# A change to a kernel

A Trainium2 kernel in Tile for eight cores. Each change is traced through the code before it is run; then its result is given, and at the end why.

## The inputs

From the reference program:

~~~python
D_MODEL = 1024
BATCH = 1
SEQ = 512
DEPTH = 2
GRID_W = 64
CTX_LEN = 256
N_MIXERS = 4
NORM_EPS = 1e-6
ROPE_THETA = 10000.0
HEAD_DIM = 64
BLOCK = 128
NEG_INF = -1e30
DIFF_HEADS = D_MODEL // (2 * HEAD_DIM)
DIFF_V_DIM = 2 * HEAD_DIM
DIFF_QK_WIDTH = 2 * DIFF_HEADS * HEAD_DIM
DIFF_V_WIDTH = DIFF_HEADS * DIFF_V_DIM
SHORT_CONV_W = 3
WIN_Q_HEADS = D_MODEL // HEAD_DIM
WIN_KV_HEADS = 4
WIN_GROUP = WIN_Q_HEADS // WIN_KV_HEADS
WINDOW = 128
SPAN = BLOCK + 2 * WINDOW
CONF_CONV_W = 31
D_FF = -(-(8 * D_MODEL) // (3 * 256)) * 256
kernel_name = "hybrid_interleaved_diffusion_block"
_drawn_inputs = setup_float32
def setup_float32(seed: int = 0) -> dict:
    key = jax.random.key(0)
    keys = iter(jax.random.split(key, 48))
    def nrm(shape, std):
        return jax.random.normal(next(keys), shape, jnp.float32) * std
    def gain(shape):
        return 1.0 + nrm(shape, 0.05)
    d = D_MODEL
    n_a, n_b, n_c, n_d = (_n_layers_of(k) for k in range(N_MIXERS))
    return {
        "x": nrm((BATCH, SEQ, d), 1.0),
        "c": nrm((BATCH, d), 1.0),
        "ctx": nrm((BATCH, CTX_LEN, d), 1.0),
        "c_ctx": nrm((d,), 1.0),
        "ada_w": nrm((DEPTH, d, 6 * d), 0.5 * d ** -0.5),
        "ada_b": nrm((DEPTH, 6 * d), 0.02),
        "norm1": gain((DEPTH, d)),
        "norm2": gain((DEPTH, d)),
        "ffn_w_gate_up": nrm((DEPTH, d, 2 * D_FF), d ** -0.5),
        "ffn_w_down": nrm((DEPTH, D_FF, d), D_FF ** -0.5),
        "diff_w_qkv": nrm((n_a, d, 2 * DIFF_QK_WIDTH + DIFF_V_WIDTH), d ** -0.5),
        "diff_w_o": nrm((n_a, DIFF_V_WIDTH, d), DIFF_V_WIDTH ** -0.5),
        "diff_q_norm": gain((n_a, HEAD_DIM)),
        "diff_k_norm": gain((n_a, HEAD_DIM)),
        "diff_lam_q1": nrm((n_a, HEAD_DIM), 0.1),
        "diff_lam_k1": nrm((n_a, HEAD_DIM), 0.1),
        "diff_lam_q2": nrm((n_a, HEAD_DIM), 0.1),
        "diff_lam_k2": nrm((n_a, HEAD_DIM), 0.1),
        "diff_subln": gain((n_a, DIFF_V_DIM)),
        "sc_w_in": nrm((n_b, d, 3 * d), d ** -0.5),
        "sc_conv_w": nrm((n_b, SHORT_CONV_W, d), SHORT_CONV_W ** -0.5),
        "sc_w_out": nrm((n_b, d, d), d ** -0.5),
        "win_w_qkv": nrm((n_c, d, (WIN_Q_HEADS + 2 * WIN_KV_HEADS) * HEAD_DIM), d ** -0.5),
        "win_w_o": nrm((n_c, d, d), d ** -0.5),
        "win_q_norm": gain((n_c, HEAD_DIM)),
        "win_k_norm": gain((n_c, HEAD_DIM)),
        "win_sink": nrm((n_c, WIN_Q_HEADS), 0.5),
        "cf_w_pw1": nrm((n_d, d, 2 * d), d ** -0.5),
        "cf_b_pw1": nrm((n_d, 2 * d), 0.01),
        "cf_dw_w": nrm((n_d, CONF_CONV_W, d), CONF_CONV_W ** -0.5),
        "cf_dw_b": nrm((n_d, d), 0.01),
        "cf_ln_g": gain((n_d, d)),
        "cf_ln_b": nrm((n_d, d), 0.01),
        "cf_w_pw2": nrm((n_d, d, d), d ** -0.5),
        "cf_b_pw2": nrm((n_d, d), 0.01),
    }
def setup_float32(seed=0):
    import zlib
    import numpy as np
    out = dict(_drawn_inputs(seed))
    spreads = {}
    factors = {'diff_q_norm': 8.0,
     'diff_k_norm': 8.0,
     'diff_lam_q1': 200.0,
     'diff_lam_k1': 3.383,
     'diff_lam_q2': 3.51,
     'diff_subln': 4.124,
     'norm2': 3.703}
    for name, (base, spread) in spreads.items():
        noise = np.random.default_rng([zlib.crc32(name.encode()), seed]).standard_normal(out[name].shape)
        drawn = base * np.exp(spread * noise) if base else spread * noise
        out[name] = jnp.asarray(drawn.astype(out[name].dtype))
    for name, factor in factors.items():
        out[name] = (out[name] * factor).astype(out[name].dtype)
    return out
def setup_inputs():
    return {k: jnp.asarray(v).astype(jnp.bfloat16) for k, v in setup_float32(0).items()}
~~~

## The kernel

This version passes the check below.

~~~python
from contextlib import ExitStack
import math
import numpy as np
import ml_dtypes
import concourse.bass as bass
from concourse import mybir
BF = mybir.dt.bfloat16
F32 = mybir.dt.float32
HF = mybir.dt.float16
ACT = mybir.ActivationFunctionType
ALU = mybir.AluOpType
AX = mybir.AxisListType
ENG = mybir.EngineType
NOSYNC = mybir.DependencyInfo(mybir.DependencyClass.NoSync, mybir.DependencyReason.DATA)
SYNC = mybir.DependencyInfo(mybir.DependencyClass.Sync, mybir.DependencyReason.DATA)
P = 128
NC = 8
GROUPS = [list(range(NC))]
EPS = 1e-6
LAM_INIT = 0.2
TAB_LE = "natural_log_exp_and_others"
TAB_SILU = "silu_and_others"
def input_shard_spec():
    return {"ffn_w_down": (None, ("core_a", "core_b", "hbm"), None)}
def _const_tables():
    m = np.zeros((P, 4, P), np.float32)
    m[:, 0] = np.eye(P)
    for i in range(P):
        if ((i % 64) // 16) % 2 == 0:
            m[i + 16, 1, i] = -1.0
        else:
            m[i - 16, 1, i] = 1.0
    m[:64, 2, :64] = 1.0
    m[64:, 2, 64:] = 1.0
    m[:, 3] = 1.0
    inv = 10000.0 ** (-np.arange(16, dtype=np.float64) / 16)
    ang = np.zeros((P, 64))
    for p in range(P):
        ang[p] = np.arange(64) * inv[p % 16]
    cs = np.stack([np.cos(ang), np.sin(ang)], axis=1).astype(np.float32)
    return m.astype(ml_dtypes.bfloat16), cs
def kernel(tc, ins, outs):
    with tc.manual_schedule(engines={ENG.PE, ENG.Activation, ENG.DVE}):
        _body(tc, ins, outs)
def _body(tc, ins, outs):
    nc = tc.nc
    out = outs[0]
    cm_np, ct_np = _const_tables()
    cm_d = nc.inline_tensor(cm_np, name="constmats")
    ct_d = nc.inline_tensor(ct_np, name="ropetab")
    es = ExitStack()
    sb = es.enter_context(tc.sbuf_pool(name="sb", bufs=1))
    pgs_ = [tc.psum_pool(name="pg", bufs=2)]
    pg = pgs_[0].__enter__()
    sp_cm = tc.sbuf_pool(name="sp", bufs=1)
    pools = [sp_cm.__enter__()]
    def T(shape, dt, name):
        return pools[0].tile(shape, dt, name=name, tag=name)
    def K(shape, dt, name):
        return sb.tile(shape, dt, name=name)
    def after(inst, prev, kind=NOSYNC):
        tc.add_manual_dep(inst.ins, prev.ins.name, kind, reason="order")
    gates = {}
    def gate(name, inst):
        for l in gates.get(name, ()):
            after(l, inst, SYNC)
    queue = []
    def ld(dst, src, win=None, lim=3):
        l = nc.sync.dma_start(out=dst, in_=src)
        if queue:
            after(l, queue[-1])
        if len(queue) >= lim:
            after(l, queue[-lim], SYNC)
        queue.append(l)
        if win:
            gates.setdefault(win, []).append(l)
        return l
    def kp(src):
        return src.rearrange("(k p) c -> p k c", p=P)
    xa = T([P, 6, 1024], BF, "xa")
    own = T([96, 1024], BF, "own")
    cm = K([P, 4, P], BF, "cm")
    ada0 = T([P, 8, 256], BF, "ada0")
    cr = T([16, P], BF, "cr")
    va = T([112, P], BF, "va")
    vb = T([21, P], BF, "vb")
    ct = T([P, 2, 64], F32, "ct")
    wqkv = T([P, 8, 384], BF, "wqkv")
    W = ins["diff_w_qkv"][0]
    xsrc = ins["x"][0].rearrange("(a p) c -> p a c", p=P)
    csrc = ins["ctx"][0].rearrange("(a p) c -> p a c", p=P)
    nc.sync.dma_start(out=cm[:], in_=cm_d[:])
    pid = nc.sync.partition_id()
    nc.scalar.dma_start(out=cr[0:8], in_=ins["c"][0].rearrange("(k p) -> k p", p=P))
    nc.scalar.dma_start(out=cr[8:16], in_=ins["c_ctx"][:].rearrange("(k p) -> k p", p=P))
    nc.scalar.dma_start(out=xa[:, 0:1, :], in_=xsrc[:, 0:1, :])
    nc.scalar.preload_act_table_set(TAB_LE)
    nc.scalar.dma_start(out=xa[:, 1:2, :], in_=xsrc[:, 1:2, :])
    nc.scalar.dma_start(out=ct[:], in_=ct_d[:])
    ld(own[0:64], ins["x"][0, bass.ds(pid * 64, 64), :], lim=99)
    ld(own[64:96], ins["ctx"][0, bass.ds(pid * 32, 32), :], lim=99)
    ld(ada0[:], kp(ins["ada_w"][0][:, bass.ds(pid * 256, 256)]), lim=99)
    nc.gpsimd.dma_start(out=va[0:16], in_=ins["norm1"].rearrange("l (k p) -> (l k) p", p=P))
    nc.gpsimd.dma_start(out=va[16:112], in_=ins["ada_b"].rearrange("l (k p) -> (l k) p", p=P))
    nc.gpsimd.dma_start(out=vb[0:16], in_=ins["norm2"].rearrange("l (k p) -> (l k) p", p=P))
    nc.gpsimd.dma_start(out=vb[16:17], in_=ins["diff_subln"][:])
    nc.gpsimd.dma_start(out=vb[17:18].rearrange("o (a c) -> o a c", a=2), in_=ins["diff_q_norm"][0:1, :].unsqueeze(1).broadcast_to([1, 2, 64]))
    nc.gpsimd.dma_start(out=vb[18:19].rearrange("o (a c) -> o a c", a=2), in_=ins["diff_k_norm"][0:1, :].unsqueeze(1).broadcast_to([1, 2, 64]))
    for j, n in enumerate(("diff_lam_q1", "diff_lam_q2", "diff_lam_k1", "diff_lam_k2")):
        nc.gpsimd.dma_start(out=vb[19 + j // 2:20 + j // 2, 64 * (j % 2):64 * (j % 2) + 64], in_=ins[n][0:1, :])
    for i in (2, 3):
        ld(xa[:, i:i + 1, :], xsrc[:, i:i + 1, :], lim=99)
    for i in range(2):
        ld(xa[:, 4 + i:5 + i, :], csrc[:, i:i + 1, :])
    def qk_cols(j):
        for m in range(2):
            c0 = (1 - j) * 128 + 64 * m
            ld(wqkv[:, :, c0:c0 + 64], kp(W[:, bass.ds(pid * 64 + (j * 1024 + m * 512), 64)]), lim=4)
    qk_cols(1)
    qk_cols(0)
    ld(wqkv[:, :, 256:384], kp(W[:, bass.ds(pid * 128 + 2048, 128)]), lim=4)
    vc = T([3, P], BF, "vc")
    ld(vc[:], ins["sc_conv_w"][0][:, bass.ds(pid * P, P)])
    ada1a = T([P, 8, 512], BF, "ada1a")
    for h in range(4):
        ld(ada1a[:, 2 * h:2 * h + 2, :], kp(ins["ada_w"][0][256 * h:256 * h + 256, bass.ds(pid * 512 + 2048, 512)]))
    wo = K([P, 8, 1024], BF, "wo")
    for h in range(8):
        ld(wo[:, h:h + 1, :], kp(ins["diff_w_o"][0][h * P:(h + 1) * P, :]))
    wgu, wd = [], []
    def load_gu(l, win=None):
        g = wgu[l]
        for j in range(4):
            for q in range(2):
                ld(g[:, 2 * j:2 * j + 2, q * 352:(q + 1) * 352],
                   kp(ins["ffn_w_gate_up"][l][256 * j:256 * j + 256, bass.ds(pid * 352 + q * 2816, 352)]), win)
    def load_d(l, win=None):
        for j in range(3):
            w = 96 if j == 2 else 128
            ld(wd[l][0:w, j, :], ins["ffn_w_down"][l][j * P:j * P + w, :], win)
    for l in range(2):
        wgu.append(K([P, 8, 704], BF, f"wgu{l}"))
        wd.append(K([P, 3, 1024], BF, f"wd{l}"))
    load_gu(0)
    ada1b = K([P, 8, 768], BF, "ada1b")
    for h in range(4):
        ld(ada1b[:, 2 * h:2 * h + 2, :], kp(ins["ada_w"][1][256 * h:256 * h + 256, bass.ds(pid * 768, 768)]))
    load_d(0)
    win = K([P, 8, 384], BF, "win")
    for q in range(2):
        for j in range(3):
            ld(win[:, 4 * q:4 * q + 4, j * 128:(j + 1) * 128], kp(ins["sc_w_in"][0][512 * q:512 * q + 512, bass.ds(pid * 128 + j * 1024, 128)]),
               "A" if (q, j) in ((1, 1), (1, 2)) else None)
    wout = K([P, 8, 1024], BF, "wout")
    for h in range(8):
        ld(wout[:, h:h + 1, :], kp(ins["sc_w_out"][0][h * P:(h + 1) * P, :]), "A")
    load_gu(1, "A")
    load_d(1, "B")
    ident, perm, bones, ones = (cm[:, j, :] for j in range(4))
    epst = K([P, 2], F32, "epst")
    nc.vector.memset(epst[:, 0:1], EPS)
    nc.vector.memset(epst[:, 1:2], -math.log(8.0))
    zz = K([P, 512], BF, "zz")
    nc.vector.memset(zz[:], 0.0)
    wp = [None]
    def warm(n, w=512, pw=None):
        if pw is None:
            pw = wp[0].tile([P, 512], F32, name="pw", tag="bk")
        for _ in range(n):
            nc.tensor.matmul(pw[:, 0:w], lhsT=zz[:, 0:P], rhs=zz[:, 0:w], start=True, stop=True)
    def gather(dst, src, pat="R p f -> S p R f"):
        with tc.collective(replica_groups=GROUPS, shared_outs=[dst], sems=1) as cc:
            (s,) = cc.sems
            inc = cc.remote_dma_broadcast_einops(dst, src, remote_sem=s, repeat=pat)
            cc.wait_inc(s, inc, acquire=[dst])
            return cc.last_trigger
    with tc.psum_pool(name="pa", bufs=4) as pa:
        wp[0] = pa
        def bank(name, dt=F32, shape=None, pool=None):
            return (pool or pa).tile(shape or [P, 512], dt, name=name, tag="bk")
        warm(3)
        cs = T([P, 2, 8, 64], F32, "cs")
        exps = []
        for p0 in (0, 32, 64, 96):
            sl = slice(p0, p0 + 32)
            if p0 % 64 == 0:
                src = ct[sl, :, 0:8].unsqueeze(3).broadcast_to([32, 2, 8, 64])
            else:
                src = ct[sl].unsqueeze(2).broadcast_to([32, 2, 8, 64])
            exps.append((cs[sl], src))
        cos, sin = (cs[:, j].rearrange("p r c -> p (r c)") for j in range(2))
        xT = T([P, 8, 512], BF, "xT")
        xcT = T([P, 8, 256], HF, "xcT")
        mA_s = T([P, 4], F32, "mA_s")
        rw_s = T([3, 96], HF, "rw_s")
        rwg = T([3, 8, 96], HF, "rwg")
        mA = T([P, 8, 4], F32, "mA")
        ew = T([3, P], BF, "ew")
        sel = T([3, 1], BF, "sel")
        e2 = T([96, 3], HF, "e2")
        br = [T([3, P], HF, f"br{j}") for j in range(3)]
        nc.vector.memset(ew[:], 64.0 * EPS)
        nc.vector.memset(ew[0:2], 0.0)
        nc.vector.memset(sel[:], 0.0)
        nc.vector.memset(sel[0:2], 1.0)
        nc.vector.memset(e2[:], 0.0)
        for t in br:
            nc.vector.memset(t[:], 0.0)
        pvc = bank("pvc", BF, [P, 1024])
        nc.tensor.transpose(pvc[:, 0:16], cr[:], ident[0:16, 0:16])
        e16 = T([P, 16], F32, "e16")
        nc.scalar.activation(e16[:], pvc[:, 0:16], ACT.Exp, scale=-1.0)
        nc.vector.tensor_scalar(out=e16[:], in0=e16[:], scalar1=1.0, scalar2=None, op0=ALU.add)
        nc.vector.reciprocal(e16[:], e16[:])
        cT = T([P, 2, 8], HF, "cT")
        nc.vector.tensor_tensor(out=cT[:].rearrange("p a k -> p (a k)"), in0=pvc[:, 0:16], in1=e16[:], op=ALU.mult)
        def flip(i, eng):
            px = bank("px", BF, [P, 8, P])
            for k in range(8):
                nc.tensor.transpose(px[:, k, :], xa[:, i, k * P:(k + 1) * P], ident)
            eng(xT[:, :, i * P:(i + 1) * P], px[:])
        flip(0, nc.vector.tensor_copy)
        flip(1, nc.vector.tensor_copy)
        warm(1)
        ss = T([96, 2], F32, "ss")
        junk = T([96, 1024], BF, "junk")
        nc.scalar.activation(junk[:], own[:], ACT.Square, accum_out=ss[:, 0:1])
        nc.scalar.activation(ss[:, 0:1], ss[:, 0:1], ACT.Ln, bias=epst[0:96, 0:1], scale=1.0 / 1024)
        nc.scalar.activation(e2[0:64, 0:1], ss[0:64, 0:1], ACT.Exp, scale=0.5)
        nc.scalar.activation(e2[64:96, 1:2], ss[64:96, 0:1], ACT.Exp, scale=0.5)
        nc.scalar.activation(e2[:, 2:3], ss[:, 0:1], ACT.Exp, scale=1.0)
        prow = bank("prow")
        nc.tensor.matmul(prow[0:3, 0:96], lhsT=e2[:], rhs=ident[0:96, 0:96], start=True, stop=True)
        nc.scalar.copy(rw_s[:], prow[0:3, 0:96])
        pm = bank("pm")
        for j in range(2):
            for k in range(8):
                nc.tensor.matmul(pm[:, 2 * j:2 * j + 2], lhsT=ada0[:, k, j * 128:(j + 1) * 128], rhs=cT[:, :, k],
                                 start=(k == 0), stop=(k == 7))
        nc.vector.tensor_copy(mA_s[:], pm[:, 0:4])
        warm(1)
        with tc.collective(replica_groups=GROUPS, shared_outs=[mA[:], rwg[:]], sems=2) as cc:
            for j, (dst, src) in enumerate(((mA, mA_s), (rwg, rw_s))):
                inc = cc.remote_dma_broadcast_einops(dst[:], src[:], remote_sem=cc.sems[j], repeat="R p f -> S p R f")
                cc.wait_inc(cc.sems[j], inc, acquire=[dst[:]])
        pv = bank("pv", BF, [P, 1024])
        nc.tensor.transpose(pv[:, 0:112], va[:], ident[0:112, 0:112])
        vaT = K([P, 112], F32, "vaT")
        nc.vector.tensor_copy(vaT[:], pv[:, 0:112])
        n1T, abT = vaT[:, 0:16], vaT[:, 16:112]
        for dst, src in exps:
            nc.gpsimd.tensor_copy(dst, src)
        warm(1)
        flip(2, nc.scalar.copy)
        flip(3, nc.vector.tensor_copy)
        warm(1)
        mAv = mA[:, :, 0:4].rearrange("p r (j c) -> p r j c", c=2)
        sh1 = T([P, 4, 2, 2], HF, "sh1")
        S1 = T([P, 4, 2, 2], F32, "S1")
        def ab(src):
            return src.rearrange("p (r j) -> p r j", j=2).unsqueeze(3).broadcast_to([P, 4, 2, 2])
        nc.vector.tensor_tensor(out=S1[:], in0=mAv[:, 4:8], in1=ab(abT[:, 8:16]), op=ALU.add)
        nc.vector.scalar_tensor_tensor(out=S1[:], in0=S1[:], scalar=1.0, in1=ab(n1T[:, 0:8]), op0=ALU.add, op1=ALU.mult)
        nc.vector.tensor_tensor(out=sh1[:], in0=mAv[:, 0:4], in1=ab(abT[:, 0:8]), op=ALU.add)
        for h in range(2):
            px = bank("px", BF, [P, 4, 256])
            for k in range(4):
                for i in range(2):
                    nc.tensor.transpose(px[:, k, i * P:(i + 1) * P], xa[:, 4 + i, (4 * h + k) * P:(4 * h + k + 1) * P], ident)
            for k in range(4 * h, 4 * h + 4):
                S = S1[:, k // 2, k % 2, 1:2]
                if h:
                    nc.scalar.activation(xcT[:, k, :], px[:, k % 4, :], ACT.Copy, scale=S)
                else:
                    nc.vector.tensor_scalar(out=xcT[:, k, :], in0=px[:, k % 4, :], scalar1=S, scalar2=None, op0=ALU.mult)
        pv2 = bank("pv2", BF, [P, 1024])
        nc.tensor.transpose(pv2[:, 0:21], vb[:], ident[0:21, 0:21])
        vbT = K([P, 21], F32, "vbT")
        nc.vector.tensor_copy(vbT[:], pv2[:, 0:21])
        vcT = K([P, 3], F32, "vcT")
        n2T = vbT[:, 0:16]
        subT, qnT, knT, cwT = vbT[:, 16:17], vbT[:, 17:18], vbT[:, 18:19], vcT[:]
        warm(2)
        Wl = T([P, 8, 384], HF, "Wl")
        def fold(eng, dst, lo, k, c):
            S = S1[:, k // 2, k % 2, c:c + 1]
            if eng is nc.scalar:
                nc.scalar.activation(dst, wqkv[:, k, lo:lo + 128], ACT.Copy, scale=S)
            else:
                eng.tensor_scalar(out=dst, in0=wqkv[:, k, lo:lo + 128], scalar1=S, scalar2=None, op0=ALU.mult)
        kT = T([P, 768], HF, "kT")
        qTs = [T([P, 256], HF, "qTa"), T([P, 256], HF, "qTb")]
        def kstep(pq, w, c0, k, src, n=512, lo=0):
            nc.tensor.matmul(pq[:, 0:n], lhsT=w[:, k, c0:c0 + 128], rhs=src[:, k, lo:lo + n], start=(k == 0), stop=False)
        def rows(lo, hi):
            return rwg[:, lo // 64:hi // 64, 0:64] if lo < 512 else rwg[:, :, 64:96]
        def v3(ap, lo):
            return ap.rearrange("p (r t) -> p r t", t=64 if lo < 512 else 32)
        def shift(pq, j, lo, hi):
            nc.tensor.matmul(v3(pq[:, 0:hi - lo], lo), lhsT=br[j][:], rhs=rows(lo, hi), start=False, stop=True)
        bcs = [T([P, 2], HF, f"bcs{j}") for j in range(3)]
        pbs = {}
        def brow(j):
            pbs[j] = p_ = bank("pbr")
            for k in range(8):
                nc.tensor.matmul(p_[:, 0:2], lhsT=wqkv[:, k, j * 128:(j + 1) * 128], rhs=sh1[:, k // 2, k % 2, :], start=(k == 0), stop=(k == 7))
            nc.scalar.copy(bcs[j][:], p_[:, 0:2])
        def brow2(j):
            nc.tensor.matmul(pbs[j][0:2, 128:256], lhsT=bcs[j][:], rhs=ident, start=True, stop=True)
            nc.scalar.copy(br[j][0:2, :], pbs[j][0:2, 128:256])
        brow(0)
        for k in range(8):
            fold(nc.vector, Wl[:, k, 0:128], 0, k, 0)
        for k in (4, 5):
            fold(nc.scalar, Wl[:, k, 128:256], 128, k, 0)
        pqk = pg.tile([P, 1024], F32, name="pqk", tag="S")
        for k in range(8):
            kstep(pqk, Wl, 0, k, xT)
            if k == 5:
                brow2(0)
        shift(pqk, 0, 0, 512)
        sqk = T([P, 512], BF, "sqk")
        nc.scalar.activation(sqk[:], pqk[:, 0:512], ACT.Square)
        pqc = pg.tile([P, 1024], F32, name="pqc", tag="S")
        brow(1)
        for k in range(8):
            kstep(pqc, wqkv, 0, k, xcT, 256)
            if k == 5:
                brow2(1)
        shift(pqc, 0, 512, 768)
        brow(2)
        lam = K([P, 8], F32, "lam")
        lq = T([P, 2], F32, "lq")
        onef = T([P, P], F32, "onef")
        nc.gpsimd.memset(onef[:], 1.0)
        nc.gpsimd.memset(lq[:], 0.0)
        for j in range(2):
            sl = slice(64 * j, 64 * j + 64)
            nc.gpsimd.tensor_tensor(out=lq[sl, j:j + 1], in0=vbT[sl, 19:20], in1=vbT[sl, 20:21], op=ALU.mult)
        nlam, Li, nlL, epsL = lam[:, 2:3], lam[:, 4:5], lam[:, 5:6], lam[:, 6:7]
        g08 = K([P, 1], F32, "g08")
        def lam_ops():
            nc.vector.scalar_tensor_tensor(out=nlam, in0=lam[:, 1:2], scalar=-LAM_INIT, in1=lam[:, 0:1], op0=ALU.add, op1=ALU.subtract)
            nc.vector.scalar_tensor_tensor(out=lam[:, 3:4], in0=nlam, scalar=-1.0, in1=nlam, op0=ALU.mult, op1=ALU.max)
            nc.vector.tensor_scalar(out=lam[:, 3:4], in0=lam[:, 3:4], scalar1=1.0, scalar2=None, op0=ALU.max)
            nc.vector.reciprocal(Li, lam[:, 3:4])
            nc.vector.tensor_tensor(out=nlL, in0=nlam, in1=Li, op=ALU.mult)
            nc.vector.scalar_tensor_tensor(out=epsL, in0=Li, scalar=EPS, in1=Li, op0=ALU.mult, op1=ALU.mult)
            nc.vector.tensor_scalar(out=g08[:], in0=subT, scalar1=1.0 - LAM_INIT, scalar2=None, op0=ALU.mult)
        def head_sq(pq, lo, n, nm):
            sq = T([P, n], BF, "sq" + nm)
            nc.scalar.activation(sq[:], pq[:, lo:lo + n], ACT.Square)
            return sq
        def head_uv(pq, lo, n, gain, nm, tlo=0):
            u = T([P, n], HF, "u" + nm)
            v = T([P, n], HF, "v" + nm)
            for t, tab in ((u, cos), (v, sin)):
                nc.vector.scalar_tensor_tensor(out=t[:], in0=pq[:, lo:lo + n], scalar=gain, in1=tab[:, tlo:tlo + n], op0=ALU.mult, op1=ALU.mult)
            return u, v
        def head_sum(lo, n, nm, sq):
            pss = bank("pss" + nm)
            nc.tensor.matmul(v3(pss[:, 0:n], lo), lhsT=ew[:], rhs=rows(lo, lo + n), start=True, stop=False)
            nc.tensor.matmul(pss[:, 0:n], lhsT=bones, rhs=sq[:], start=False, stop=True)
            return pss
        def head_r(n, nm, pss, bias):
            r = T([P, n], F32, "r" + nm)
            nc.scalar.activation(r[:], pss[:, 0:n], ACT.Ln, scale=1.0 / 64)
            nc.scalar.activation(r[:], r[:], ACT.Exp, scale=-0.5, bias=bias)
            return r
        def head_rope(n, nm, uv):
            pr = bank("pr" + nm)
            nc.tensor.matmul(pr[:, 0:n], lhsT=ident, rhs=uv[0][:], start=True, stop=False)
            nc.tensor.matmul(pr[:, 0:n], lhsT=perm, rhs=uv[1][:], start=False, stop=True)
            return pr
        rt = T([P, 6], F32, "rt")
        rwt = T([3, 768], HF, "rwt")
        nc.gpsimd.tensor_copy(v3(rwt[:, 0:512], 0), rows(0, 512))
        nc.gpsimd.tensor_copy(v3(rwt[:, 512:768], 512), rows(512, 768))
        for k in range(4):
            fold(nc.vector, Wl[:, k, 128:256], 128, k, 0)
        for k in (6, 7):
            fold(nc.gpsimd, Wl[:, k, 128:256], 128, k, 0)
        for k in range(8):
            fold(nc.gpsimd, Wl[:, k, 256:384], 256, k, 0)
        sqc = head_sq(pqc, 0, 256, "c")
        pssk = head_sum(0, 512, "k", sqk)
        pqa = bank("pqa")
        for k in range(8):
            kstep(pqa, Wl, 128, k, xT, 256, 0)
        shift(pqa, 1, 0, 256)
        uvk = head_uv(pqk, 0, 512, knT, "k")
        rk = head_r(512, "k", pssk, 0.0)
        sq0 = head_sq(pqa, 0, 256, "qa")
        uv0 = head_uv(pqa, 0, 256, qnT, "qa")
        pssc = head_sum(512, 256, "c", sqc)
        rc = head_r(256, "c", pssc, 0.0)
        prk = head_rope(512, "k", uvk)
        pss0 = head_sum(0, 256, "qa", sq0)
        r0_ = head_r(256, "qa", pss0, epst[:, 1:2])
        brow2(2)
        pr0 = head_rope(256, "qa", uv0)
        nc.vector.tensor_tensor(out=kT[:, 0:512], in0=prk[:], in1=rk[:], op=ALU.mult)
        nc.vector.scalar_tensor_tensor(out=kT[:, 512:768], in0=pqc[:, 0:256], scalar=knT, in1=rc[:], op0=ALU.mult, op1=ALU.mult)
        nc.vector.tensor_tensor(out=qTs[0][:], in0=pr0[:, 0:256], in1=r0_[:], op=ALU.mult)
        cTk = K([P, 8], HF, "cTk")
        nc.gpsimd.tensor_copy(cTk[:], cT[:, 0, :])
        mB_s = T([P, 4], F32, "mB_s")
        mB = K([P, 8, 4], F32, "mB")
        spools = [pg, pg]
        scount = [0]
        def stile(nm, dt=F32):
            p_ = spools[scount[0] % 3]
            scount[0] += 1
            return p_.tile([P, 1024 if dt is F32 else 2048], dt, name=nm, tag="S")
        st = {}
        def s_mm(i, m):
            if m == 0:
                st[i] = dict(sm=T([P, 8], F32, f"sm{i}"), dd=T([P, 2, P], BF, f"dd{i}"), e=[], S=[])
            S = stile("S")
            st[i]["S"].append(S)
            for lo, hi in ((0, 512), (512, 768)):
                nc.tensor.matmul(S[:, lo:hi], lhsT=qTs[i // 2][64 * m:64 * m + 64, (i % 2) * P:(i % 2 + 1) * P], rhs=kT[64 * m:64 * m + 64, lo:hi],
                                 start=True, stop=True)
        def s_max(i, m):
            nc.vector.tensor_reduce(out=st[i]["sm"][:, m:m + 1], in_=st[i]["S"][m][:, 0:768], axis=AX.X, op=ALU.max, negate=True)
        def s_exp(i, m):
            sm = st[i]["sm"]
            e = T([P, 768], BF, f"e{i % 3}_{m}")
            nc.scalar.activation(e[:], st[i]["S"][m][:, 0:768], ACT.Exp, bias=sm[:, m:m + 1], scale=1.0, accum_out=sm[:, 2 + m:3 + m])
            st[i]["e"].append(e)
        pl = bank("pl")
        for i in range(6):
            nc.tensor.matmul(pl[:, 256 + i:257 + i], lhsT=rwt[:, i * P:(i + 1) * P], rhs=sel[:], start=True, stop=True)
        nc.tensor.matmul(pl[:, 264:266], lhsT=onef[:], rhs=lq[:], start=True, stop=True)
        nc.scalar.activation(lam[:, 0:2], pl[:, 264:266], ACT.Exp)
        nc.vector.reciprocal(rt[:], pl[:, 256:262])
        pmm = bank("pmm")
        for j in range(4):
            for k in range(8):
                nc.tensor.matmul(pmm[:, 64 * j:64 * j + 64], lhsT=ada1a[:, k, j * 128:(j + 1) * 128],
                                 rhs=cT[:, 0, k:k + 1].broadcast_to([P, 64]), start=(k == 0), stop=(k == 7))
        lam_ops()
        s_mm(0, 0)
        s_max(0, 0)
        s_mm(0, 1)
        s_max(0, 1)
        nc.scalar.copy(mB_s[:], pmm[:, 0:256].rearrange("p (j o) -> p j o", o=64)[:, :, 0])
        gather(mB[:], mB_s[:])
        s_exp(0, 0)
    oTn = K([P, 512], BF, "oTn")
    oall = K([P, 8, 64], BF, "oall")
    mB1 = K([P, 8, 6], F32, "mB1")
    nag0 = [K([P, 8, 2, 64], BF, f"nag0{q}") for q in range(4)]
    nag0r = K([P, 8, 64], F32, "nag0r")
    mod0 = K([P, 4, 8], F32, "mod0")
    S2a = K([P, 8], F32, "S2a")
    sh2a = K([P, 8], HF, "sh2a")
    h0 = K([P, 8, 64], F32, "h0")
    dw = K([P, 3, P], BF, "dw")
    b0 = K([P, 8], F32, "b0")
    mB1_s = K([P, 6], F32, "mB1_s")
    COLS = [(0, 128), (128, 256), (256, 352)]
    GU = [(352 * h + c0, 352 * h + c1) for h in range(2) for c0, c1 in COLS]
    def col_mm(pb_, w, tiles, sh, n=64):
        for j, (c0, c1) in enumerate(tiles):
            for k in range(8):
                nc.tensor.matmul(pb_[0:c1 - c0, n * j:n * j + n], lhsT=w[:, k, c0:c1], rhs=sh[:, k:k + 1].broadcast_to([P, n]),
                                 start=(k == 0), stop=(k == 7))
    def col_take(pb_, n, b, w=64):
        cols = pb_[:, 0:6 * w].rearrange("p (j o) -> p j o", o=w)[:, :, 0]
        if n == 6:
            for lo in (0, 3):
                nc.vector.tensor_copy(b[:, lo:lo + 2], cols[:, lo:lo + 2])
                nc.vector.tensor_copy(b[0:96, lo + 2:lo + 3], cols[0:96, lo + 2:lo + 3])
        else:
            nc.vector.tensor_copy(b[:, 0:n], cols[:, 0:n])
    ro = T([P, 512], F32, "ro")
    osq = T([P, 256], BF, "osq")
    osqb = T([P, 256], BF, "osqb")
    with tc.psum_pool(name="pb", bufs=1, reuse_waits="tile") as pb, tc.psum_pool(name="pb1", bufs=1, reuse_waits="tile") as pb1:
        def scores(i, m):
            s_mm(i, m)
            s_max(i, m)
            s_exp(i, m)
        def weights(i):
            sm = st[i]["sm"]
            nc.vector.reciprocal(sm[:, 4:6], sm[:, 2:4])
            for mm in range(2):
                (nc.gpsimd if mm and i < 3 else nc.vector).tensor_scalar(out=st[i]["dd"][:, mm, :], in0=ident, scalar1=sm[:, 4 + mm:5 + mm],
                                        scalar2=(Li if mm == 0 else nlL), op0=ALU.mult, op1=ALU.mult)
        def combine(i):
            pt = st[i]["pt"] = stile("pt")
            for kt in range(6):
                for m in range(2):
                    nc.tensor.matmul(pt[:, kt * P:(kt + 1) * P], lhsT=st[i]["e"][m][:, kt * P:(kt + 1) * P], rhs=st[i]["dd"][:, m, :],
                                     start=(m == 0), stop=(m == 1))
            st[i]["at"] = T([P, 6, P], BF, f"at{i}")
        def evac(i, eng):
            eng(st[i]["at"][:].rearrange("p k q -> p (k q)"), st[i]["pt"][:, 0:768])
        def values(i):
            po = vbank if i < 2 else py
            for kt in range(6):
                nc.tensor.matmul(po[:, 256 + i % 2 * P:384 + i % 2 * P], lhsT=vv[:, kt, :], rhs=st[i]["at"][:, kt, :],
                                 start=(kt == 0), stop=(kt == 5))
        def onorm1(lo, hi):
            po = (vbank if lo == 0 else py)[:, 256:512]
            nc.scalar.activation(osqb[:] if lo else osq[:, 0:256], po, ACT.Square)
            if lo:
                st["pos"] = pos = stile("pos")
                nc.tensor.matmul(pos[:, 0:256], lhsT=ones, rhs=osq[:, 0:256], start=True, stop=True)
                nc.tensor.matmul(pos[:, 512:768], lhsT=ones, rhs=osqb[:], start=True, stop=True)
        def onorm2(lo, hi):
            po, pos = (vbank if lo == 0 else py)[:, 256:512], st["pos"][:, 2 * lo:2 * lo + 256]
            nc.scalar.activation(ro[:, lo:hi], pos, ACT.Ln, bias=epsL, scale=1.0 / 128)
            nc.scalar.activation(ro[:, lo:hi], ro[:, lo:hi], ACT.Exp, scale=-0.5)
            nc.vector.scalar_tensor_tensor(out=oTn[:, lo:hi], in0=po, scalar=g08[:, 0:1], in1=ro[:, lo:hi], op0=ALU.mult, op1=ALU.mult)
        py = pb1.tile([P, 512], F32, name="py", tag="py")
        vv = T([P, 6, P], BF, "vv")
        def vproj(lo, hi):
            for i in range(lo, hi):
                src, o = (xT, 0) if i < 4 else (xcT, 4)
                w = (Wl if i < 4 else wqkv)[:, :, 256:384]
                d = pvv[:, i * P:(i + 1) * P] if i < 4 else py[:, (i - 4) * P:(i - 3) * P]
                for k in range(8):
                    nc.tensor.matmul(d, lhsT=src[:, k, (i - o) * P:(i - o + 1) * P], rhs=w[:, k, :], start=(k == 0), stop=False)
                nc.tensor.matmul(d, lhsT=rwt[:, i * P:(i + 1) * P], rhs=br[2][:], start=False, stop=True)
        spools.append(pb)
        s_mm(1, 0)
        s_max(1, 0)
        for k in range(8):
            kstep(py, Wl, 128, k, xT, 256, 256)
        shift(py, 1, 256, 512)
        sq1 = head_sq(py, 0, 256, "qb")
        s_exp(0, 1)
        uv1 = head_uv(py, 0, 256, qnT, "qb", 256)
        pvv = pb1.tile([P, 512], F32, name="pvv", tag="pt")
        vproj(0, 1)
        s_mm(1, 1)
        s_max(1, 1)
        nc.tensor.matmul(v3(py[:, 256:512], 256), lhsT=ew[:], rhs=rows(256, 512), start=True, stop=False)
        nc.tensor.matmul(py[:, 256:512], lhsT=bones, rhs=sq1[:], start=False, stop=True)
        r1 = T([P, 256], F32, "rqb")
        nc.scalar.activation(r1[:], py[:, 256:512], ACT.Ln, scale=1.0 / 64)
        nc.scalar.activation(r1[:], r1[:], ACT.Exp, scale=-0.5, bias=epst[:, 1:2])
        s_exp(1, 0)
        nc.vector.tensor_tensor(out=mod0[:].rearrange("p b c -> p (b c)"), in0=mB[:].rearrange("p r j -> p (r j)"), in1=abT[:, 16:48], op=ALU.add)
        nc.vector.scalar_tensor_tensor(out=S2a[:], in0=mod0[:, 2, :], scalar=1.0, in1=n2T[:, 0:8], op0=ALU.add, op1=ALU.mult)
        nc.vector.tensor_copy(sh2a[:], mod0[:, 1, :])
        vproj(1, 2)
        for h in range(2):
            nc.tensor.matmul(py[:, 0:256], lhsT=ident if h == 0 else perm, rhs=uv1[h][:], start=(h == 0), stop=(h == 1))
        nc.vector.tensor_tensor(out=qTs[1][:], in0=py[:, 0:256], in1=r1[:], op=ALU.mult)
        weights(0)
        s_exp(1, 1)
        vproj(2, 3)
        s_mm(2, 0)
        s_max(2, 0)
        s_mm(2, 1)
        s_max(2, 1)
        vproj(3, 4)
        s_exp(2, 0)
        weights(1)
        s_mm(3, 0)
        vproj(4, 6)
        s_exp(2, 1)
        for i in range(6):
            src = pvv[:, i * P:(i + 1) * P] if i < 4 else py[:, (i - 4) * P:(i - 3) * P]
            if i > 1:
                nc.scalar.activation(vv[:, i, :], src, ACT.Copy, scale=rt[:, i:i + 1])
            else:
                nc.vector.tensor_scalar(out=vv[:, i, :], in0=src, scalar1=rt[:, i:i + 1], scalar2=None, op0=ALU.mult)
        s_max(3, 0)
        s_mm(3, 1)
        weights(2)
        s_max(3, 1)
        combine(0)
        s_exp(3, 0)
        evac(0, nc.vector.tensor_copy)
        s_exp(3, 1)
        col_mm(py, wgu[0], GU, sh2a, 32)
        vbank = pb1.tile([P, 512], F32, name="vbank", tag="pt")
        combine(1)
        weights(3)
        evac(1, nc.scalar.copy)
        combine(2)
        evac(2, nc.scalar.copy)
        combine(3)
        values(0)
        col_take(py, 6, b0, 32)
        evac(3, nc.scalar.copy)
        values(1)
        values(2)
        onorm1(0, 256)
        values(3)
        onorm1(256, 512)
        onorm2(0, 256)
        pxo = stile("pxo", BF)
        for k in range(8):
            nc.tensor.transpose(pxo[:, k * 64:(k + 1) * 64], own[0:64, k * P:(k + 1) * P], ident[0:64, 0:64])
        nc.tensor.transpose(pxo[:, 512:515], vc[:], ident[0:3, 0:3])
        pbm = stile("pbm")
        onorm2(256, 512)
        for j in range(6):
            for k in range(8):
                nc.tensor.matmul(pbm[:, 512 + 64 * j:576 + 64 * j], lhsT=ada1b[:, k, j * 128:(j + 1) * 128],
                                 rhs=cTk[:, k:k + 1].broadcast_to([P, 64]), start=(k == 0), stop=(k == 7))
        nc.vector.tensor_copy(h0[:].rearrange("p k t -> p (k t)"), pxo[:, 0:512])
        nc.vector.tensor_copy(vcT[:], pxo[:, 512:515])
        nc.vector.tensor_copy(mB1_s[:], pbm[:, 512:896].rearrange("p (j o) -> p j o", o=64)[:, :, 0])
        for j in range(3):
            nc.gpsimd.tensor_scalar(out=dw[:, j, :], in0=ident, scalar1=vcT[:, j:j + 1], scalar2=1.0, op0=ALU.mult, op1=ALU.mult)
    sp_cm.__exit__(None, None, None)
    pools[0] = es.enter_context(tc.sbuf_pool(name="sl", bufs=1, reuse_waits="tile"))
    pgs_[0].__exit__(None, None, None)
    pg = es.enter_context(tc.psum_pool(name="pg2", bufs=2, reuse_waits="tile"))
    pf = es.enter_context(tc.psum_pool(name="pf", bufs=6, reuse_waits="tile"))
    wp[0] = pg
    def fb(name, dt=F32, shape=None):
        return pf.tile(shape or [P, 512], dt, name=name, tag="bk")
    PAIRS = [(0, 2), (2, 4), (4, 6), (6, 8)]
    DOWN = [(0, 3), (3, 5), (5, 7), (7, 8)]
    def piece_of(k, pieces):
        return next((q, k - lo) for q, (lo, hi) in enumerate(pieces) if k < hi)
    AG = "R p f -> S p R f"
    def send(dst, src, sem, a2a=False):
        kw = dict(rearrange="R p S f -> S p R f") if a2a else dict(repeat=AG)
        return box[0].remote_dma_broadcast_einops(dst, src, remote_sem=sem, **kw)
    def flat(t):
        return t[:].rearrange("p r f t -> p r (f t)")
    class Spread:
        def __init__(self, nm, h, S, dst, rdst, sems, pieces):
            self.h, self.S, self.dst, self.rdst, self.sems, self.pieces = h, S, dst, rdst, sems, pieces
            self.sq = T([P, 8, 64], BF, "nsq")
            self.a = [T([P, hi - lo, 64], BF, f"na{hi - lo}{q}") for q, (lo, hi) in enumerate(pieces)]
            self.r = T([P, 64], F32, "nr")
            self.n = 0
        def rhs(self, k):
            q, i = piece_of(k, self.pieces)
            return self.dst[q][:, :, i, :]
        def piece(self, q):
            lo, hi = self.pieces[q]
            nc.vector.tensor_tensor(out=self.a[q][:], in0=self.h[:, lo:hi, :], in1=self.S[:, lo:hi].unsqueeze(2).broadcast_to([P, hi - lo, 64]), op=ALU.mult)
            nc.scalar.activation(self.sq[:, lo:hi, :], self.h[:, lo:hi, :], ACT.Square)
            inc = send(flat(self.dst[q]), self.a[q][:].rearrange("p f t -> p (f t)"), self.sems[q])
            box[0].wait_inc(self.sems[q], inc, acquire=[flat(self.dst[q])])
        def add(self, q):
            if q == 0:
                self.pss = pg.tile([P, 512], F32, name="nss", tag="bk")
            for k in range(*self.pieces[q]):
                nc.tensor.matmul(self.pss[:, 0:64], lhsT=ones, rhs=self.sq[:, k, :], start=(self.n == 0), stop=(self.n == 7))
                self.n += 1
        def close(self):
            nc.scalar.activation(self.r[:], self.pss[:, 0:64], ACT.Ln, bias=epst[:, 0:1], scale=1.0 / 1024)
            nc.scalar.activation(self.r[:], self.r[:], ACT.Exp, scale=-0.5)
            inc = send(self.rdst[:], self.r[:], self.sems[4])
            self.trigger = box[0].last_trigger
            box[0].wait_inc(self.sems[4], inc, acquire=[self.rdst[:]])
            self.rall = self.rdst[:].rearrange("p r t -> p (r t)")
    def out_proj(w, act_in, hin, gate_, hn, sp_):
        for q in range(4):
            py = fb("py", shape=[P, 2, 64])
            for j, f in enumerate(range(*PAIRS[q])):
                for k in range(8):
                    nc.tensor.matmul(py[:, j, :], lhsT=w[:, k, f * P:(f + 1) * P], rhs=act_in[:, k, :], start=(k == 0), stop=(k == 7))
            for j, f in enumerate(range(*PAIRS[q])):
                nc.vector.scalar_tensor_tensor(out=hn[:, f, :], in0=py[:, j, :], scalar=gate_[:, f:f + 1],
                                               in1=hin[:, f, :], op0=ALU.mult, op1=ALU.add)
            sp_.piece(q)
            if q in (1, 2):
                sp_.add(q - 1)
    def col_bias(w, tiles, sh, nm):
        pb_ = fb("pbias")
        col_mm(pb_, w, tiles, sh)
        b = T([P, 8], F32, "bias" + nm)
        col_take(pb_, len(tiles), b)
        return b
    def ffn(l, sp_, bias, g2, rcv, rsems, fin, mid, between):
        pgs = [fb(f"pgu{j}") for j in range(6)]
        act = []
        def mmu(j, ks):
            c0, c1 = GU[j]
            for k in ks:
                nc.tensor.matmul(pgs[j][0:c1 - c0, :], lhsT=wgu[l][:, k, c0:c1], rhs=sp_.rhs(k),
                                 start=(k == 0), stop=(k == 7))
        for n, j in enumerate((0, 3, 1, 4, 2, 5)):
            mmu(j, range(0, 2))
            if n == 0:
                sp_.add(2)
            if n == 1:
                sp_.add(3)
                sp_.close()
                gate("A" if l == 0 else "C", sp_.trigger)
                nc.scalar.preload_act_table_set(TAB_SILU)
        for j in (0, 3, 1, 4, 2, 5):
            mmu(j, range(2, 8))
        rall = sp_.rall
        for j in range(3):
            w = COLS[j][1] - COLS[j][0]
            t = T([P, 512], F32, f"tg{j % 2}")
            nc.vector.tensor_tensor(out=t[0:w], in0=pgs[j][0:w], in1=rall[0:w], op=ALU.mult)
            sg = T([P, 512], BF, f"sg{j}")
            nc.scalar.activation(sg[0:w], t[0:w], ACT.Silu, bias=bias[0:w, j:j + 1])
            u = T([P, 512], F32, f"tu{j % 2}")
            nc.vector.tensor_tensor(out=u[0:w], in0=pgs[3 + j][0:w], in1=rall[0:w], op=ALU.mult)
            a = T([P, 512], BF, f"act{j}")
            nc.vector.scalar_tensor_tensor(out=a[0:w], in0=u[0:w], scalar=bias[0:w, 3 + j:4 + j], in1=sg[0:w], op0=ALU.add, op1=ALU.mult)
            act.append((a, w))
        if l == 0:
            nc.scalar.preload_act_table_set(TAB_LE)
        mid()
        snd = [T([P, 8, hi - lo, 64], BF, f"snd{q}") for q, (lo, hi) in enumerate(DOWN)]
        def mm(pd, ft, j, cols=slice(0, 512), dst=slice(0, 512)):
            a, w = act[j]
            nc.tensor.matmul(pd[:, dst], lhsT=wd[l][0:w, j, ft * P:(ft + 1) * P], rhs=a[0:w, cols], start=(j == 0), stop=(j == 2))
        def evac(pd, ft, eng, s0=0, n=8):
            q, i = piece_of(ft, DOWN)
            dst = snd[q][:, s0:s0 + n, i, :]
            src = pd[:, 0:n * 64].rearrange("p (s t) -> p s t", s=n)
            if eng is nc.scalar:
                nc.scalar.activation(dst, src, ACT.Copy, scale=g2[:, ft:ft + 1])
            else:
                nc.vector.tensor_scalar(out=dst, in0=src, scalar1=g2[:, ft:ft + 1], scalar2=None, op0=ALU.mult)
        def summed(q):
            n = DOWN[q][1] - DOWN[q][0]
            pr = fb("prs", shape=[P, n, 64])
            for r in range(8):
                nc.tensor.matmul(pr[:], lhsT=ident, rhs=rcv[q][:, r, :, :], start=(r == 0), stop=(r == 7))
            return pr
        pds = [pg.tile([P, 512], F32, name="pd", tag="bk") for _ in range(2)] + [fb("pd") for _ in range(2)]
        for j in range(2):
            for ft in range(4):
                mm(pds[ft], ft, j)
        for ft in range(8):
            if ft < 4:
                pd = pds[ft]
                mm(pd, ft, 2)
            elif ft < 7:
                pd = fb("pd")
                for j in range(3):
                    mm(pd, ft, j)
            if ft < 7:
                evac(pd, ft, nc.vector if ft % 2 == 0 else nc.scalar)
            else:
                halves = [fb("pd") for _ in range(2)]
                for h in range(2):
                    for j in range(3):
                        mm(halves[h], ft, j, slice(256 * h, 256 * h + 256), slice(0, 256))
                    evac(halves[h], ft, (nc.scalar, nc.vector)[h], 4 * h, 4)
            q, i = piece_of(ft, DOWN)
            if ft + 1 == DOWN[q][1]:
                inc = send(flat(rcv[q]), snd[q][:].rearrange("p s f t -> p s (f t)"), rsems[q], True)
                box[0].wait_inc(rsems[q], inc, acquire=[flat(rcv[q])])
        for q in range(4):
            between(q)
            fin(q, summed(q))
    box = [None]
    def fresh(pool, nm, pieces):
        return ([pool([P, 8, hi - lo, 64], BF, f"{nm}{q}") for q, (lo, hi) in enumerate(pieces)], pool([P, 8, 64], F32, f"{nm}r"))
    mod1 = K([P, 6, 8], F32, "mod1")
    S1b = K([P, 8], F32, "S1b")
    S2b = K([P, 8], F32, "S2b")
    shb = K([P, 2, 8], HF, "shb")
    h1 = K([P, 8, 64], F32, "h1")
    with tc.collective(replica_groups=GROUPS, shared_outs=[oall[:], mB1[:]] + [flat(t) for t in nag0], sems=6) as cc:
        box[0] = cc
        inc = send(oall[:], oTn[:].rearrange("p (s t) -> p s t", s=8), cc.sems[0], True)
        cc.wait_inc(cc.sems[0], inc, acquire=[oall[:]])
        inc = send(mB1[:], mB1_s[:], cc.sems[5])
        cc.wait_inc(cc.sems[5], inc, acquire=[mB1[:]])
        sp0 = Spread("0", h1, S2a, nag0, nag0r, cc.sems[1:5] + [None], PAIRS)
        out_proj(wo, oall, h0, mod0[:, 0, :], h1, sp0)
    nc.vector.tensor_tensor(out=mod1[:].rearrange("p b c -> p (b c)"), in0=mB1[:].rearrange("p r j -> p (r j)"), in1=abT[:, 48:96], op=ALU.add)
    nc.vector.scalar_tensor_tensor(out=S1b[:], in0=mod1[:, 1, :], scalar=1.0, in1=n1T[:, 8:16], op0=ALU.add, op1=ALU.mult)
    nc.vector.scalar_tensor_tensor(out=S2b[:], in0=mod1[:, 4, :], scalar=1.0, in1=n2T[:, 8:16], op0=ALU.add, op1=ALU.mult)
    for j, src in enumerate((0, 3)):
        nc.vector.tensor_copy(shb[:, j, :], mod1[:, src, :])
    rcv0 = [T([P, 8, hi - lo, 64], BF, f"rcv0{q}") for q, (lo, hi) in enumerate(DOWN)]
    rcv1 = [T([P, 8, hi - lo, 64], BF, f"rcv1{q}") for q, (lo, hi) in enumerate(DOWN)]
    nag1, nag1r = fresh(T, "nag1", DOWN)
    nag2, nag2r = fresh(T, "nag2", PAIRS)
    gall = T([P, 8, 64], BF, "gall")
    oas = [T([64, 8, (hi - lo) * P], BF, f"oa{q}") for q, (lo, hi) in enumerate(DOWN)]
    h2 = K([P, 8, 64], F32, "h2")
    h3 = K([P, 8, 64], F32, "h3")
    outs_ = [flat(t) for t in rcv0 + rcv1 + nag1 + nag2] + [nag0r[:], nag1r[:], nag2r[:], gall[:]] + [t[:] for t in oas]
    with tc.collective(replica_groups=GROUPS, shared_outs=outs_, sems=24) as cc:
        box[0] = cc
        sm_ = cc.sems
        sp0.sems[4] = sm_[23]
        sp1 = Spread("1", h2, S1b, nag1, nag1r, sm_[4:9], DOWN)
        bcv = []
        def mid0():
            bcv.append(col_bias(win, [(0, 128), (128, 256), (256, 384)], shb[:, 0, :], "c"))
        def fin0(q, pr):
            lo, hi = DOWN[q]
            nc.vector.tensor_tensor(out=h2[:, lo:hi, :], in0=pr[:], in1=h1[:, lo:hi, :], op=ALU.add)
            sp1.piece(q)
            if q:
                sp1.add(q - 1)
        pcv = []
        def mmc(j, ks):
            for k in ks:
                nc.tensor.matmul(pcv[j][:], lhsT=win[:, k, j * P:(j + 1) * P], rhs=sp1.rhs(k), start=(k == 0), stop=(k == 7))
        def between0(q):
            if q == 3:
                pcv.extend(fb(f"pcv{j}") for j in range(3))
                for j in (1, 2):
                    mmc(j, range(0, 3))
        ffn(0, sp0, b0, mod0[:, 3, :], rcv0, sm_[0:4], fin0, mid0, between0)
        bcv = bcv[0]
        mmc(1, range(3, 5))
        sp1.add(3)
        sp1.close()
        gate("B", sp1.trigger)
        mmc(2, range(3, 5))
        mmc(1, range(5, 8))
        mmc(2, range(5, 8))
        mmc(0, range(0, 8))
        rall = sp1.rall
        tcv = T([P, 512], F32, "tcv")
        nc.vector.tensor_tensor(out=tcv[:], in0=pcv[1][:], in1=rall, op=ALU.mult)
        csb = T([P, 512], F32, "csb")
        nc.scalar.activation(csb[:], tcv[:], ACT.Identity, bias=bcv[:, 1:2])
        tuv = T([P, 512], F32, "tuv")
        nc.vector.tensor_tensor(out=tuv[:], in0=pcv[2][:], in1=rall, op=ALU.mult)
        cu = T([P, 514], BF, "cu")
        nc.vector.memset(cu[:, 0:1], 0.0)
        nc.vector.memset(cu[:, 513:514], 0.0)
        nc.vector.scalar_tensor_tensor(out=cu[:, 1:513], in0=tuv[:], scalar=bcv[:, 2:3], in1=csb[:], op0=ALU.add, op1=ALU.mult)
        tb = T([P, 512], F32, "tb")
        nc.vector.tensor_tensor(out=tb[:], in0=pcv[0][:], in1=rall, op=ALU.mult)
        gg = T([P, 512], BF, "gg")
        for hf in range(2):
            c = slice(256 * hf, 256 * hf + 256)
            pcc = fb("pcc")
            for j in range(3):
                nc.tensor.matmul(pcc[:, 0:256], lhsT=dw[:, j, :], rhs=cu[:, 256 * hf + j:256 * hf + j + 256], start=(j == 0), stop=(j == 2))
            nc.vector.scalar_tensor_tensor(out=gg[:, c], in0=tb[:, c], scalar=bcv[:, 0:1], in1=pcc[:, 0:256], op0=ALU.add, op1=ALU.mult)
        inc = send(gall[:], gg[:].rearrange("p (s t) -> p s t", s=8), sm_[9], True)
        cc.wait_inc(sm_[9], inc, acquire=[gall[:]])
        b1 = col_bias(wgu[1], GU, shb[:, 1, :], "1")
        sp2 = Spread("2", h3, S2b, nag2, nag2r, sm_[10:15], PAIRS)
        out_proj(wout, gall, h2, mod1[:, 2, :], h3, sp2)
        hb = K([P, 8, 64], BF, "hb")
        obs = [T([64, (hi - lo) * P], BF, f"ob{q}") for q, (lo, hi) in enumerate(DOWN)]
        oinc = []
        def out_piece(q):
            pot = fb("pot", BF, [P, 1024])
            lo, hi = DOWN[q]
            for k in range(lo, hi):
                nc.tensor.transpose(pot[0:64, (k - lo) * P:(k - lo + 1) * P], hb[:, k, :], ident)
            (nc.vector.tensor_copy if q % 2 else nc.scalar.copy)(obs[q][:], pot[0:64, 0:(hi - lo) * P])
            oinc.append(send(oas[q][:], obs[q][:], sm_[19 + q]))
        def fin1(q, pr):
            lo, hi = DOWN[q]
            nc.vector.tensor_tensor(out=hb[:, lo:hi, :], in0=pr[:], in1=h3[:, lo:hi, :], op=ALU.add)
            out_piece(q)
        def between1(q):
            pass
        ffn(1, sp2, b1, mod1[:, 5, :], rcv1, sm_[15:19], fin1, lambda: None, between1)
        for q in range(4):
            cc.wait_inc(sm_[19 + q], oinc[q], acquire=[oas[q][:]])
    for q, (lo, hi) in enumerate(DOWN):
        nc.sync.dma_start(out=out[0, :, lo * P:hi * P].rearrange("(r t) c -> t r c", r=8), in_=oas[q][:])
    es.close()
~~~

## The check

Each version is built for the chip and then run in the instruction-level simulator with its race detector on. The run must end, and the outputs must be finite and agree with the reference within bounds. A version can fail by a data race, a semaphore race, a deadlock, NaN or inf, wrong values, a read of memory that it has not written, or a refusal by the build. The simulator fills memory that was never written with NaN and refuses most reads of bytes that still belong to an earlier tile. Tile gives a tile its slot at its first write; tiles of one tag take their slots in the order in which the code first writes them, while other ready work may be reordered; a deadlock over slots is found when the kernel is built. The race detector takes semaphore waits and drains, with what follows from them, as order. Queue order serves between TensorE's matmuls and transposes, except in the row-tile case below; on another engine it does not order a compute instruction's write after an earlier compute instruction's read, whatever the distance. It also counts as data races, when nothing orders them, two engines on one PSUM bank and 32-partition quadrant, reads included; two matmuls from different row tiles of one tiling mode into one bank and quadrant; and two Pool instructions in which different Q7 cores both read or both write the same 16 partitions, the cores being counted from each operand's start partition. A wait on an engine's compute instruction covers its earlier compute instructions. Most reads of SBUF or PSUM bytes last written under another tensor's name are refused, padding included.

## Change 1, to the kernel above

~~~diff
--- before.py
+++ after.py
@@ -4,6 +4,7 @@
 import ml_dtypes
 import concourse.bass as bass
 from concourse import mybir
+from concourse.libnrt import get_dma_mask_from_physical, logical_to_physical_core_id, CoreAddress
 BF = mybir.dt.bfloat16
 F32 = mybir.dt.float32
 HF = mybir.dt.float16
@@ -843,14 +844,12 @@
         out_proj(wout, gall, h2, mod1[:, 2, :], h3, sp2)
         hb = K([P, 8, 64], BF, "hb")
         obs = [T([64, (hi - lo) * P], BF, f"ob{q}") for q, (lo, hi) in enumerate(DOWN)]
-        oinc = []
         def out_piece(q):
             pot = fb("pot", BF, [P, 1024])
             lo, hi = DOWN[q]
             for k in range(lo, hi):
                 nc.tensor.transpose(pot[0:64, (k - lo) * P:(k - lo + 1) * P], hb[:, k, :], ident)
             (nc.vector.tensor_copy if q % 2 else nc.scalar.copy)(obs[q][:], pot[0:64, 0:(hi - lo) * P])
-            oinc.append(send(oas[q][:], obs[q][:], sm_[19 + q]))
         def fin1(q, pr):
             lo, hi = DOWN[q]
             nc.vector.tensor_tensor(out=hb[:, lo:hi, :], in0=pr[:], in1=h3[:, lo:hi, :], op=ALU.add)
@@ -858,8 +857,17 @@
         def between1(q):
             pass
         ffn(1, sp2, b1, mod1[:, 5, :], rcv1, sm_[15:19], fin1, lambda: None, between1)
-        for q in range(4):
-            cc.wait_inc(sm_[19 + q], oinc[q], acquire=[oas[q][:]])
-    for q, (lo, hi) in enumerate(DOWN):
-        nc.sync.dma_start(out=out[0, :, lo * P:hi * P].rearrange("(r t) c -> t r c", r=8), in_=oas[q][:])
+        for arm in tc.SwitchCoreId([ENG.Pool], n=128):
+            me = arm.logical % NC
+            chip = [logical_to_physical_core_id(arm.logical - me + r, 0) for r in range(NC)]
+            to = CoreAddress.from_physical(chip[0])
+            masks = [get_dma_mask_from_physical(c, chip[0]) for c in chip]
+            for q in range(4):
+                cc.remote_dma(oas[q][:, me, :], obs[q][:], remote_sem=sm_[19 + q], pid=to.pnc, routing_id=to.rid, dma_engine_mask=masks[me])
+            if me == 0:
+                for q in range(4):
+                    cc.wait_inc(sm_[19 + q], sum(m.bit_count() for m in masks), acquire=[oas[q][:]])
+    with tc.If(pid == 0):
+        for q, (lo, hi) in enumerate(DOWN):
+            nc.sync.dma_start(out=out[0, :, lo * P:hi * P].rearrange("(r t) c -> t r c", r=8), in_=oas[q][:])
     es.close()
~~~

### Trace

1. The hunks, in the order of the diff.
   - The import adds `get_dma_mask_from_physical`, `logical_to_physical_core_id` and `CoreAddress`.
   - `oinc = []` and the `send(oas[q][:], obs[q][:], sm_[19 + q])` inside `out_piece` go. That was a broadcast of each `obs[q]` to all eight cores.
   - The four `cc.wait_inc(sm_[19 + q], oinc[q], acquire=[oas[q][:]])` go.
   - A `tc.SwitchCoreId([ENG.Pool], n=128)` comes in. Each arm issues four `cc.remote_dma` into `oas[q][:, me, :]`, and arms with `me == 0` wait on `sm_[19..22]`.
   - The four output DMAs on `nc.sync` move under `tc.If(pid == 0)`.
   - No PSUM bank, tag or pool changes.

2. Shapes. `DOWN` is (0,3), (3,5), (5,7), (7,8). `obs[q]` is [64, 384], [64, 256], [64, 256], [64, 128]. `oas[q]` is [64, 8, 384] and so on, so `oas[q][:, me, :]` is [64, 384] for q = 0 and [64, 128] for q = 3. Source and destination agree, both are BF, both start at partition 0, and both lie in SBUF, which a DMA may reach. The last dimension is contiguous: 768 bytes for q = 0, 256 for q = 3. This closes in bounds for `me` from 0 to 7.

3. Arms by hand. Arm 0: `me` = 0, `chip` lists logical 0 to 7, and `to` is logical 0. Arm 5: `me` = 5, `arm.logical - me` = 0, the same `chip`, the same target, slot 5. Arm 127: `me` = 7, base 120, target logical 120. Eight consecutive cores therefore share one target, and each writes its own slot `me`. The eight writers touch disjoint ranges. Slot r must hold tokens 64r to 64r+63, since `own[0:64]` is loaded from `pid * 64`; the store's `(r t) c -> t r c` with r = 8 reads it that way. Order is kept provided `pid` equals `arm.logical % NC`, and the group `list(range(NC))` fits that.

4. Semaphore values. Could the wait pass early or never? A sender `me` uses `dma_engine_mask=masks[me]`, and `masks[r]` is built from `chip[r]` to `chip[0]`. The receiver waits for `sum(m.bit_count() for m in masks)`, all eight senders including itself. If each participating engine adds 1, sender r brings `masks[r].bit_count()`, and the sum is the exact total. The Trainium skill's DMA page says that each participating engine's last descriptor is a strongly ordered +1 which lands only after that engine's data; its rule that an ordinary DMA is topped up to 16 concerns local DMAs. How `cc.remote_dma` counts under a mask is not printed. The sum is plainly written for one increment per engine. Only the complete total meets the wait, so no partial set of senders can satisfy it.

5. Are the semaphores shared with another stream? In this collective `sm_[0:4]` go to `rcv0`, 4 to 8 to `sp1`, 9 to `gall`, 10 to 14 to `sp2`, 15 to 18 to `rcv1`, and 23 to `sp0`. Numbers 19 to 22 belonged only to `oas`, and their old increments have gone with the removed `send`. One user per semaphore remains. On cores 1 to 7 these semaphores receive nothing and nothing waits on them. That question closes.

6. Source readiness. `obs[q]` is written by `nc.vector.tensor_copy` for odd q and `nc.scalar.copy` for even q, inside `ffn(1, ...)`, which is traced before the switch. The remote DMA names `obs[q][:]` as its source, so the tile dependency gives Pool a wait on each writer. Each `ob{q}` has its own tag and is never rewritten, so no later write can overtake the read.

7. Destination readiness on core 0. Could a fast core write `oas` on core 0 while older bytes there are in use? `oas` tiles stay in `outs_`, given to `shared_outs` when the collective opens, as are `rcv1` and `gall`. The `oas` tags are unique and nothing else writes them. The handshake tied to `shared_outs` is untouched.

8. Deadlock. On core 0 Pool issues its own four sends first and then waits, so its own contribution does not stand behind the wait. Cores 1 to 7 send without waiting. Each sender depends on its own layer-1 FFN, whose `rcv1` exchange was issued before the switch. Could that exchange's sends sit behind the wait on Pool? They come earlier in the text, and `obs` depends on them through `summed(q)`, so Pool cannot reach the switch's sends before them. No cycle appears.

9. The store on core 0. `nc.sync` reads `oas[q][:]` under `tc.If(pid == 0)`. `pid` comes from `nc.sync.partition_id()`, the engine that issues the DMAs. The bytes of all eight slots arrive under the `oas` names, and the acquire of `oas[q][:]` in arm 0 orders the read after the full count. On cores 1 to 7 `oas` is never filled, but the guarded read does not run there, so no unwritten memory is read. The Pool wait inside an arm must carry to SP; control blocks are scheduled as discrete units with semaphores generated by the framework, which covers the tiles touched inside.

10. The output on cores 1 to 7. Formerly every core wrote the whole of `out`; now only core 0 does. Would an unwritten `out` elsewhere be judged? The check says that outputs must agree with the reference; which core's copy it reads is not printed. `input_shard_spec` names only an input, and every earlier core wrote an identical full copy, which is consistent with one copy being read. This stays open and is the chief risk for NaN.

11. Remaining hazards. The transposes in this kernel are TensorE ones, so no crossbar transpose meets the remote writes. Two transfers into `oas` never overlap in bytes. Space is unchanged.

12. Weighing. Shapes, slots, semaphore totals, sources and waits all close. The riskiest new access is the SP read of `oas` on core 0, closed by `cc.wait_inc(sm_[19 + q], sum(m.bit_count() for m in masks), acquire=[oas[q][:]])`. What remains is the unwritten `out` on other cores and the unseen builder handling of a wait inside one arm. The forecast is a pass.

Verdict before the run: it passes the check (chance of passing: 66 in 100).

### Result

The version passed the check.

## Why change 1 passed

A near version read memory that it had not written, or went out of bounds:

~~~text
concourse.bass_interp.WorkerFailure: Worker process crashed during simulation: 3 (exit code 1), 4 (exit code 1), 5 (exit code 1), 6 (exit code 1), 7 (exit code 1), 8 (exit code 1)
Worker 3 raised RuntimeError: Attempt to read data for sbuf tensor oa0_1134 (id: 148) accessed memory that's potentially conflicting with
- xT_221 (line 59, id: 28)
(The other workers' errors are in this exception's `raised`, and on stderr.)
~~~

From that version to this one:

~~~diff
--- before.py
+++ after.py
@@ -868,5 +868,6 @@
                 for q in range(4):
                     cc.wait_inc(sm_[19 + q], sum(m.bit_count() for m in masks), acquire=[oas[q][:]])
-    for q, (lo, hi) in enumerate(DOWN):
-        nc.sync.dma_start(out=out[0, :, lo * P:hi * P].rearrange("(r t) c -> t r c", r=8), in_=oas[q][:])
+    with tc.If(pid == 0):
+        for q, (lo, hi) in enumerate(DOWN):
+            nc.sync.dma_start(out=out[0, :, lo * P:hi * P].rearrange("(r t) c -> t r c", r=8), in_=oas[q][:])
     es.close()
~~~

The riskiest place is the final store. Every arm sends with `pid=to.pnc`, and `to` comes from `chip[0]`, so all eight slots of `oas[q]` fill on core 0 only; cores 1 to 7 receive not even their own slot.

`with tc.If(pid == 0):` keeps the SP reads of `oas[q][:]` off those cores. The near version differs only by lacking that guard. Its read of `oa0` was refused as conflicting with `xT`, whose pool `sp` was closed before pool `sl`, which holds `oas`, opened. Without the guard, a core that got no data still read the tile. The rule is the checker's: most reads of SBUF or PSUM bytes last written under another tensor's name are refused, this one among them.

On core 0 the order comes from `acquire=[oas[q][:]]`. By the settled tool facts, `cc.wait_inc` only declares the count, and a reader after the join waits for the largest count over the arms, and only the arms with `me == 0`, arm 0 among them, declare one. That count, `sum(m.bit_count() for m in masks)`, covers all eight senders, each using `masks[me]`. On the other cores the join pads the count, so nothing hangs there, and nothing but the guard stops the read. Each sender writes a separate slot `me`, and `sm_[19 + q]` serves nothing else.

The trace in hindsight. The forecast was right. Step 9 decided it: unfilled `oas` on cores 1 to 7, and the guarded read.

- Step 5, "nothing waits on them": the join pads those cores up to the largest count, and every announced count is waited for at the kernel's end.
- Step 8, "Pool issues its own four sends first and then waits": by default `cc.wait_inc` executes nothing and holds no engine.
- Step 9, "The Pool wait inside an arm must carry to SP": there is no Pool wait; the later read of the acquired buffers waits for the declared count.

Step 4 rested on an unprinted increment count under a mask, and step 10 on which copy of `out` is judged. The pass settles both for this check, and also step 12's doubt about a wait declared in one arm.

To carry over. When a broadcast becomes a send to one core, check that every later read of the receive buffer runs only on the core that is filled; a count declared in one arm does not keep the other cores from reading.
